# A change to a kernel

A Trainium2 kernel in Tile for eight cores. Each change is traced through the code before it is run; then its result is given, and at the end why.

## The reference

~~~python
import math
import jax, jax.numpy as jnp
from jax import lax
import numpy as np
D_MODEL = 1024
BATCH = 1
SEQ = 512
DEPTH = 1
DEC_BATCH = 1
DEC_SEQ = 512
PAST_LEN = 128
N_HEADS = 8
QK_NOPE_DIM = 128
QK_ROPE_DIM = 64
QK_HEAD_DIM = QK_NOPE_DIM + QK_ROPE_DIM
V_HEAD_DIM = 128
Q_LORA_RANK = 384
KV_LORA_RANK = 256
ATTN_WIDTH = N_HEADS * V_HEAD_DIM
CONV_WIDTH = D_MODEL
CONV_KERNEL = 31
CONV_PAD = (CONV_KERNEL - 1) // 2
ROPE_THETA = 10000.0
Q_BLOCK = 128
EPS = 1e-6
SPLIT_SIZES = (Q_LORA_RANK, KV_LORA_RANK, QK_ROPE_DIM, ATTN_WIDTH, 2 * CONV_WIDTH, CONV_WIDTH, D_MODEL, D_MODEL)
D_IN = Q_LORA_RANK + KV_LORA_RANK + QK_ROPE_DIM + ATTN_WIDTH + 2 * CONV_WIDTH + CONV_WIDTH + D_MODEL + D_MODEL
kernel_name = "hybrid_mla_conformer_gated_encoder"
def rms_norm(x, g):
    xf = x.astype(jnp.float32)
    y = xf * lax.rsqrt(jnp.mean(xf * xf, axis=-1, keepdims=True) + EPS) * g.astype(jnp.float32)
    return y.astype(x.dtype)
def layer_norm(x, g, b):
    xf = x.astype(jnp.float32)
    mu = jnp.mean(xf, axis=-1, keepdims=True)
    var = jnp.mean(jnp.square(xf - mu), axis=-1, keepdims=True)
    y = (xf - mu) * lax.rsqrt(var + EPS) * g.astype(jnp.float32) + b.astype(jnp.float32)
    return y.astype(x.dtype)
def split_columns(p):
    outs = []
    off = 0
    for n in SPLIT_SIZES:
        outs.append(p[..., off:off + n])
        off += n
    return outs
def rope_tables(seq_len, dtype):
    half = QK_ROPE_DIM // 2
    inv_freq = 1.0 / (ROPE_THETA ** (jnp.arange(half, dtype=jnp.float32) / half))
    ang = jnp.arange(seq_len, dtype=jnp.float32)[:, None] * inv_freq[None, :]
    return jnp.cos(ang).astype(dtype)[None, :, None, :], jnp.sin(ang).astype(dtype)[None, :, None, :]
def apply_rope(x, cos, sin):
    x1, x2 = x[..., :QK_ROPE_DIM // 2], x[..., QK_ROPE_DIM // 2:]
    return jnp.concatenate([x1 * cos - x2 * sin, x2 * cos + x1 * sin], axis=-1)
def blocked_attention(q, k, v):
    B, S, H, dh = q.shape
    nb = S // Q_BLOCK
    scale = 1.0 / math.sqrt(QK_HEAD_DIM)
    qb = jnp.transpose(q.reshape(B, nb, Q_BLOCK, H, dh), (1, 0, 2, 3, 4))
    def one_block(qi):
        s = jnp.einsum('bqhd,bkhd->bhqk', qi, k).astype(jnp.float32) * scale
        p = jax.nn.softmax(s, axis=-1).astype(v.dtype)
        return jnp.einsum('bhqk,bkhd->bqhd', p, v)
    o = lax.map(one_block, qb)
    return jnp.transpose(o, (1, 0, 2, 3, 4)).reshape(B, S, H * V_HEAD_DIM)
def hybrid_layer(x, norm_g, w_in, q_lora_g, w_uq, kv_lora_g, w_ukv, q_head_g, k_head_g, w_o_attn,
                 dw_kernel, dw_bias, conv_ln_g, conv_ln_b, w_pw2, w_out):
    B, S, _ = x.shape
    h = rms_norm(x, norm_g)
    proj = jnp.einsum('bsd,de->bse', h, w_in)
    c_q, c_kv, k_rope, gate_a, conv_in, gate_c, mg_a, mg_c = split_columns(proj)
    q = jnp.einsum('bsr,re->bse', rms_norm(c_q, q_lora_g), w_uq).reshape(B, S, N_HEADS, QK_HEAD_DIM)
    kv = jnp.einsum('bsr,re->bse', rms_norm(c_kv, kv_lora_g), w_ukv).reshape(B, S, N_HEADS, QK_NOPE_DIM + V_HEAD_DIM)
    k_nope, v = kv[..., :QK_NOPE_DIM], kv[..., QK_NOPE_DIM:]
    k_rope_h = jnp.broadcast_to(k_rope[:, :, None, :], (B, S, N_HEADS, QK_ROPE_DIM))
    k = jnp.concatenate([k_nope, k_rope_h], axis=-1)
    q = rms_norm(q, q_head_g)
    k = rms_norm(k, k_head_g)
    cos, sin = rope_tables(S, x.dtype)
    q = jnp.concatenate([q[..., :QK_NOPE_DIM], apply_rope(q[..., QK_NOPE_DIM:], cos, sin)], axis=-1)
    k = jnp.concatenate([k[..., :QK_NOPE_DIM], apply_rope(k[..., QK_NOPE_DIM:], cos, sin)], axis=-1)
    attn = blocked_attention(q, k, v)
    y_a = jnp.einsum('bse,ed->bsd', attn * jax.nn.silu(gate_a), w_o_attn)
    u = conv_in[..., :CONV_WIDTH] * jax.nn.sigmoid(conv_in[..., CONV_WIDTH:])
    kern = dw_kernel.astype(u.dtype)[:, None, :]
    u = lax.conv_general_dilated(u, kern, window_strides=(1,), padding=[(CONV_PAD, CONV_PAD)],
                                 dimension_numbers=('NWC', 'WIO', 'NWC'),
                                 feature_group_count=CONV_WIDTH) + dw_bias
    u = jax.nn.silu(layer_norm(u, conv_ln_g, conv_ln_b)) * jax.nn.silu(gate_c)
    y_c = jnp.einsum('bsc,cd->bsd', u, w_pw2)
    merged = jax.nn.sigmoid(mg_a) * y_a + jax.nn.sigmoid(mg_c) * y_c
    return x + jnp.einsum('bsd,de->bse', merged, w_out)
def setup_float32(seed: int = 0) -> dict:
    key = jax.random.key(0)
    ks = jax.random.split(key, 20)
    f32 = jnp.float32
    def w(k, shape, fan_in):
        return jax.random.normal(k, shape, f32) * (fan_in ** -0.5)
    def gain(k, shape):
        return 1.0 + 0.02 * jax.random.normal(k, shape, f32)
    return {
        "x_prompt": jax.random.normal(ks[0], (BATCH, SEQ, D_MODEL), f32),
        "x_sample": jax.random.normal(ks[1], (DEC_BATCH, DEC_SEQ, D_MODEL), f32),
        "norm_g": gain(ks[2], (DEPTH, D_MODEL)),
        "w_in": w(ks[3], (DEPTH, D_MODEL, D_IN), D_MODEL),
        "q_lora_g": gain(ks[4], (DEPTH, Q_LORA_RANK)),
        "w_uq": w(ks[5], (DEPTH, Q_LORA_RANK, N_HEADS * QK_HEAD_DIM), Q_LORA_RANK),
        "kv_lora_g": gain(ks[6], (DEPTH, KV_LORA_RANK)),
        "w_ukv": w(ks[7], (DEPTH, KV_LORA_RANK, N_HEADS * (QK_NOPE_DIM + V_HEAD_DIM)), KV_LORA_RANK),
        "q_head_g": gain(ks[8], (DEPTH, QK_HEAD_DIM)),
        "k_head_g": gain(ks[9], (DEPTH, QK_HEAD_DIM)),
        "w_o_attn": w(ks[10], (DEPTH, ATTN_WIDTH, D_MODEL), ATTN_WIDTH),
        "dw_kernel": w(ks[11], (DEPTH, CONV_KERNEL, CONV_WIDTH), CONV_KERNEL),
        "dw_bias": 0.02 * jax.random.normal(ks[12], (DEPTH, CONV_WIDTH), f32),
        "conv_ln_g": gain(ks[13], (DEPTH, CONV_WIDTH)),
        "conv_ln_b": 0.02 * jax.random.normal(ks[14], (DEPTH, CONV_WIDTH), f32),
        "w_pw2": w(ks[15], (DEPTH, CONV_WIDTH, D_MODEL), CONV_WIDTH),
        "w_out": w(ks[16], (DEPTH, D_MODEL, D_MODEL), D_MODEL),
    }
def reference_float32(x_prompt, x_sample, norm_g, w_in, q_lora_g, w_uq, kv_lora_g, w_ukv, q_head_g, k_head_g,
              w_o_attn, dw_kernel, dw_bias, conv_ln_g, conv_ln_b, w_pw2, w_out):
    y_prompt = x_prompt
    y_sample = x_sample
    for l in range(DEPTH):
        layer_args = (norm_g[l], w_in[l], q_lora_g[l], w_uq[l], kv_lora_g[l], w_ukv[l], q_head_g[l], k_head_g[l],
                      w_o_attn[l], dw_kernel[l], dw_bias[l], conv_ln_g[l], conv_ln_b[l], w_pw2[l], w_out[l])
        y_prompt = hybrid_layer(y_prompt, *layer_args)
        y_sample = hybrid_layer(y_sample, *layer_args)
    return (y_prompt, y_sample)
_drawn_inputs = setup_float32
def setup_float32(seed=0):
    import zlib
    import numpy as np
    out = dict(_drawn_inputs(seed))
    spreads = {}
    factors = {'norm_g': 8.0,
     'q_lora_g': 8.0,
     'kv_lora_g': 8.0,
     'q_head_g': 8.0,
     'k_head_g': 8.0,
     'dw_bias': 25.884,
     'conv_ln_g': 37.222,
     'conv_ln_b': 38.838}
    for name, (base, spread) in spreads.items():
        noise = np.random.default_rng([zlib.crc32(name.encode()), seed]).standard_normal(out[name].shape)
        drawn = base * np.exp(spread * noise) if base else spread * noise
        out[name] = __import__('jax').numpy.asarray(drawn.astype(out[name].dtype))
    for name, factor in factors.items():
        out[name] = (out[name] * factor).astype(out[name].dtype)
    return out
def setup_inputs():
    return {k: jnp.asarray(v).astype(jnp.bfloat16) for k, v in setup_float32(0).items()}
def reference(**inputs):
    out = reference_float32(**{k: v.astype(jnp.float32) for k, v in inputs.items()})
    return jax.tree.map(lambda v: v.astype(jnp.bfloat16), out)
~~~

## The kernel

This version passes the check below.

~~~python
import contextlib
import math
import numpy as np
import ml_dtypes
import concourse.bass as bass
from concourse.libnrt import PhysicalAddress, get_dma_mask_from_physical, physical_to_logical_core_id
from concourse import mybir
BF = mybir.dt.bfloat16
F32 = mybir.dt.float32
F16 = mybir.dt.float16
I32 = mybir.dt.int32
AF = mybir.ActivationFunctionType
OP = mybir.AluOpType
AX = mybir.AxisListType
ABH = ("core_a", "core_b", "hbm")
GROUPS = [list(range(8))]
EPS = 1e-6
def input_shard_spec():
    return {
        "x_prompt": (None, ABH, None),
        "x_sample": (None, ABH, None),
        "w_uq": (None, None, ABH),
        "w_ukv": (None, None, ABH),
        "dw_kernel": (None, None, ABH),
        "dw_bias": (None, ABH),
    }
def _consts():
    b = ml_dtypes.bfloat16
    mask = np.zeros((128, 32), np.float32)
    for p in range(128):
        mask[p, p % 32] = 0.5
    sel = np.zeros((32, 4, 8), np.float32)
    for s in range(4):
        for i in range(8):
            sel[4 * i + s, s, i] = 1.0
    selp = np.zeros((128, 32), np.float32)
    selp[:32] = sel.reshape(32, 32)
    cb = np.concatenate([mask, selp], axis=1).astype(b)
    half = 32
    inv = 1.0 / (10000.0 ** (np.arange(half, dtype=np.float32) / np.float32(half)))
    ang = np.arange(512, dtype=np.float32)[None, :] * inv.astype(np.float32)[:, None]
    c, s = np.cos(ang).astype(np.float32), np.sin(ang).astype(np.float32)
    ct = np.concatenate([c, c, -s, s], axis=0).astype(np.float32)
    return cb, ct
def kernel(tc, ins, outs):
    nc = tc.nc
    cb_np, ct_np = _consts()
    cb_d = nc.inline_tensor(cb_np, name="cb_const")
    ct_d = nc.inline_tensor(ct_np, name="ct_const")
    w_in = ins["w_in"]
    E = mybir.EngineType
    with tc.sbuf_pool(name="sb", bufs=1) as sb, tc.psum_pool(name="ps", bufs=8) as psp, tc.sbuf_pool(name="tf", bufs=4) as tf, tc.sbuf_pool(name="ab", bufs=3) as ab:
        with contextlib.ExitStack() as order:
            order.enter_context(tc.manual_schedule(engines={E.PE, E.SP, E.DVE, E.Activation}))
            _body(tc, nc, ins, outs, w_in, cb_d, ct_d, sb, psp, tf, ab)
def _body(tc, nc, ins, outs, w_in, cb_d, ct_d, sb, psp, tf, ab):
    def T(name, shape, dt=BF, tag=None):
        return sb.tile(shape, dt, name=name, tag=tag or name)
    def F(name, shape):
        return tf.tile(shape, F32, name=name, tag="f")
    def PS(name):
        return psp.tile([128, 512], F32, name=name, tag="b")
    mm = nc.tensor.matmul
    sp, act, dve, pool = nc.sync, nc.scalar, nc.vector, nc.gpsimd
    wz = T("wz", [128, 512], tag="junk")
    dve.memset(wz[:], 0.0)
    wps = PS("wps")
    for _ in range(10):
        mm(wps[:], lhsT=wz[:, 0:128], rhs=wz[:], start=True, stop=True)
    xt = T("xt", [128, 1024])
    sp.dma_start(out=xt[0:64, :], in_=ins["x_prompt"][0])
    act.dma_start(out=xt[64:128, :], in_=ins["x_sample"][0])
    identt = T("identt", [128, 128])
    pool.memset(identt[:], 0.0)
    pool.affine_select(out=identt[:], in_=identt[:], compare_op=OP.not_equal, fill=1.0, base=0, pattern=[[-1, 128]], channel_multiplier=1)
    ident = identt[:]
    gn = T("gn", [8, 128])
    act.dma_start(out=gn[:], in_=ins["norm_g"][0].rearrange("(c p) -> c p", p=128))
    cb = T("cb", [128, 64])
    mask = cb[:, 0:32]
    sel = cb[0:32, 32:64]
    wlat = [T(f"wlat{h}", [128, 4, 768], tag=f"R{h}") for h in range(2)]
    for h in range(4):
        sp.dma_start(
            out=wlat[h // 2][:, 2 * (h % 2) : 2 * (h % 2) + 2, 0:704],
            in_=w_in[0, h * 256 : h * 256 + 256, 0:704].rearrange("(c p) e -> p c e", p=128),
        )
    dwk = T("dwk", [32, 128])
    dve.memset(dwk[:], 0.0)
    gl = T("gl", [5, 128])
    pool.dma_start(out=gl[0:3, :], in_=ins["q_lora_g"][0].rearrange("(c p) -> c p", p=128))
    pool.dma_start(out=gl[3:5, :], in_=ins["kv_lora_g"][0].rearrange("(c p) -> c p", p=128))
    pool.dma_start(out=dwk[0:31, :], in_=ins["dw_kernel"][0])
    gr = T("gr", [2, 128])
    for i, g in enumerate(("q_head_g", "k_head_g")):
        pool.dma_start(out=gr[i : i + 1, 0:64], in_=ins[g][0][128:192].unsqueeze(0))
    gh = T("gh", [19, 128])
    for i, g in enumerate(("q_head_g", "k_head_g")):
        pool.dma_start(out=gh[i : i + 1, :], in_=ins[g][0][0:128].unsqueeze(0))
    pool.dma_start(out=gh[2:3, :], in_=ins["dw_bias"][0].rearrange("(c p) -> c p", p=128))
    pid = nc.sync.partition_id()
    def load_cols(t, col, n):
        sp.dma_start(out=t[:], in_=w_in[0, :, bass.ds(col, n)].rearrange("(c p) e -> p c e", p=128))
    wca = T("wca", [128, 8, 128])
    wcb = T("wcb", [128, 8, 128])
    load_cols(wcb, pid * 128 + 2752, 128)
    sp.dma_start(out=cb[:], in_=cb_d[:, :])
    sp.dma_start(out=gh[3:11, :], in_=ins["conv_ln_g"][0].rearrange("(c p) -> c p", p=128))
    sp.dma_start(out=gh[11:19, :], in_=ins["conv_ln_b"][0].rearrange("(c p) -> c p", p=128))
    eps1 = T("eps1", [128, 1], F32)
    dve.memset(eps1[:], EPS)
    warm = T("warm", [128, 1], F32)
    act.activation(warm[:], eps1[:], AF.Sqrt)
    ones = T("ones", [128, 128])
    dve.memset(ones[:], 1.0)
    halfm = T("halfm", [128, 128])
    dve.memset(halfm[:], 0.5)
    eps192 = T("eps192", [128, 1], F32)
    dve.memset(eps192[:], 192.0 * EPS)
    junk = T("junk2", [128, 1024], tag="sqkn")
    ssx = T("ssx", [128, 1], F32)
    ssx2 = T("ssx2", [128, 1], F32)
    act.activation(junk[:, 0:512], xt[:, 0:512], AF.Square, accum_out=ssx[:])
    dve.scalar_tensor_tensor(out=junk[:, 512:1024], in0=xt[:, 512:1024], scalar=1.0, in1=xt[:, 512:1024], op0=OP.mult, op1=OP.mult, accum_out=ssx2[:])
    ssx3 = T("ssx3", [128, 1], F32)
    dve.tensor_scalar(ssx3[:], ssx2[:], 1.0 / 1024, EPS, op0=OP.mult, op1=OP.add)
    stdx = T("stdx", [128, 1], F32)
    act.activation(stdx[:], ssx[:], AF.Sqrt, scale=1.0 / 1024, bias=ssx3[:])
    rx = T("rx", [128, 1], F32)
    dve.reciprocal(rx[:], stdx[:])
    dx = T("dx", [128, 128])
    dve.tensor_scalar(dx[:], ident, rx[:], None, op0=OP.mult)
    for h in range(2):
        act.copy(wlat[h][:, :, 704:736], wlat[h][:, :, 672:704])
        act.copy(wlat[h][:, :, 736:768], wlat[h][:, :, 640:672])
    hown = [T(f"hown{b}", [128, 2, 128]) for b in range(4)]
    hall = [T(f"hall{b}", [128, 2, 8, 128]) for b in range(4)]
    Gn = T("Gn", [128, 8], F32)
    gps = PS("gps")
    tps = [PS(f"tp{b}") for b in range(4)]
    for b in range(4):
        tp = tps[b]
        for c in range(2):
            k = 2 * b + c
            mm(tp[:, c * 128 : c * 128 + 128], lhsT=xt[:, k * 128 : k * 128 + 128], rhs=dx[:], start=True, stop=True)
        if b == 0:
            mm(gps[:, 0:8], lhsT=gn[:], rhs=ident[0:8, 0:8], start=True, stop=True)
            dve.tensor_copy(Gn[:], gps[:, 0:8])
        dve.tensor_tensor(
            out=hown[b][:], in0=tp[:, 0:256].rearrange("p (c t) -> p c t", c=2),
            in1=Gn[:, 2 * b : 2 * b + 2].unsqueeze(2).to_broadcast([128, 2, 128]), op=OP.mult)
        if b == 0:
            dve.tensor_copy(wca[0:1, 0, 0:1], hown[0][0:1, 0, 0:1])
            upad = T("upad", [128, 2, 544])
            dve.memset(upad[:], 0.0)
    load_cols(wca, pid * 128 + 1728, 128)
    with tc.collective(replica_groups=GROUPS, shared_outs=[h[:] for h in hall], sems=4, stream="h") as cc:
        incs = [cc.remote_dma_broadcast_einops(hall[b][:], hown[b][:], remote_sem=cc.sems[b], repeat="R p c t -> S p c R t") for b in range(4)]
        for b in range(4):
            cc.wait_inc(cc.sems[b], incs[b], acquire=[hall[b][:]])
    wga = T("wga", [128, 8, 128])
    wukv = T("wukv", [128, 2, 256])
    wuq = T("wuq", [128, 3, 256])
    ct = T("ct", [128, 512], F32)
    wgc = T("wgc", [128, 8, 128])
    wmg = [T(f"wmg{k}", [128, 8, 128]) for k in range(2)]
    dve.tensor_copy(wga[0:1, 0, 0:1], hown[3][0:1, 0, 0:1])
    load_cols(wga, pid * 128 + 704, 128)
    sp.dma_start(out=wukv[:], in_=ins["w_ukv"][0].rearrange("(c p) e -> p c e", p=128))
    glp = PS("glp")
    lq, lk, stL = PS("lq"), PS("lk"), PS("stL")
    sqL = T("sqL", [128, 5, 128])
    dve.tensor_copy(gr[:, 64:96], gr[:, 32:64])
    dve.tensor_copy(gr[:, 96:128], gr[:, 0:32])
    stdL = T("stdL", [128, 2, 128], F32)
    rL = T("rL", [128, 2, 128], F32)
    lat = [T("latk", [128, 3, 128]), T("latq", [128, 3, 128])]
    la = [T("lak", [128, 8, 3, 128], tag="R2"), T("laq", [128, 8, 3, 128], tag="R3")]
    def latmm(pt, base, h):
        for c in range(4 * h, 4 * h + 4):
            for b in range(3):
                mm(pt[:, b * 128 : b * 128 + 128],
                   lhsT=wlat[h][:, c % 4, base + b * 128 : base + b * 128 + 128],
                   rhs=hown[c // 2][:, c % 2, :], start=c == 0 and b == 0, stop=c == 7 and b == 2)
    latmm(lk, 384, 0)
    latmm(lq, 0, 0)
    latmm(lk, 384, 1)
    act.activation(sqL[:, 3:5, :], lk[:, 0:256], AF.Square)
    act.copy(lat[0][:, 2, :], lk[:, 256:384])
    latmm(lq, 0, 1)
    mm(glp[:, 0:5], lhsT=gl[:], rhs=ident[0:5, 0:5], start=True, stop=True)
    GL = T("GL", [128, 5], F32)
    dve.tensor_copy(GL[:], glp[:, 0:5])
    act.activation(sqL[:, 0:3, :], lq[:, 0:384], AF.Square)
    for b in range(2):
        mm(stL[:, 128:256], lhsT=ones[:], rhs=sqL[:, 3 + b, :], start=b == 0, stop=b == 1)
    act.activation(stdL[:, 1, :], stL[:, 128:256], AF.Sqrt, scale=1.0 / 256, bias=eps1[:])
    dve.reciprocal(rL[:, 1, :], stdL[:, 1, :])
    for b in range(2):
        dve.scalar_tensor_tensor(
            out=lat[0][:, b, :], in0=lk[:, b * 128 : b * 128 + 128], scalar=GL[:, 3 + b : 4 + b],
            in1=rL[:, 1, :], op0=OP.mult, op1=OP.mult)
    dve.tensor_copy(wuq[0:1, 0, 0:1], lat[0][0:1, 0, 0:1])
    sp.dma_start(out=wuq[:, :, 0:192], in_=ins["w_uq"][0].rearrange("(c p) e -> p c e", p=128))
    pa = [PS(f"pa{h}") for h in range(2)]
    pb = [PS(f"pb{h}") for h in range(2)]
    def convmm(b, ws=(0, 1)):
        for i in ws:
            w, pp = ((wcb, pb), (wca, pa))[i]
            for c in (2 * b, 2 * b + 1):
                for h in range(2):
                    mm(pp[h][:], lhsT=w[:, c, :], rhs=hall[b][:, c % 2, 4 * h : 4 * h + 4, :], start=c == 0, stop=c == 7)
    convmm(0, (0,))
    for b in range(3):
        mm(stL[:, 0:128], lhsT=ones[:], rhs=sqL[:, b, :], start=b == 0, stop=b == 2)
    kps = PS("kps")
    mm(kps[:, 32:34], lhsT=gr[:], rhs=ident[0:2, 0:2], start=True, stop=True)
    mm(kps[:, 64:83], lhsT=gh[:], rhs=ident[0:19, 0:19], start=True, stop=True)
    GR = T("GR", [128, 2], F32)
    dve.tensor_copy(GR[:], kps[:, 32:34])
    GH = T("GH", [128, 19], F32)
    dve.tensor_copy(GH[:], kps[:, 64:83])
    gqk = T("gqk", [128, 1], F32)
    dve.tensor_mul(gqk[:], GH[:, 0:1], GH[:, 1:2])
    bias_c = GH[:, 2:3]
    dve.tensor_scalar(GH[:, 3:19], GH[:, 3:19], 0.25, None, op0=OP.mult)
    kpt = PS("kpt")
    for s in range(4):
        for j in range(4):
            mm(kpt[32 * s : 32 * s + 32, j * 8 : j * 8 + 8], lhsT=dwk[:, 32 * j : 32 * j + 32], rhs=sel[:, s * 8 : s * 8 + 8],
               start=True, stop=True, tile_position=(0, 32 * s))
    kcol = T("kcol", [128, 32])
    dve.tensor_copy(kcol[:], kpt[:, 0:32])
    convmm(0, (1,))
    act.activation(stdL[:, 0, :], stL[:, 0:128], AF.Sqrt, scale=1.0 / 384, bias=eps1[:])
    dve.reciprocal(rL[:, 0, :], stdL[:, 0, :])
    for b in range(3):
        dve.scalar_tensor_tensor(
            out=lat[1][:, b, :], in0=lq[:, b * 128 : b * 128 + 128], scalar=GL[:, b : b + 1],
            in1=rL[:, 0, :], op0=OP.mult, op1=OP.mult)
    f2 = lambda ap: ap.rearrange("p b t -> p (b t)")
    with tc.collective(replica_groups=GROUPS, shared_outs=[t[:] for t in la], sems=2, stream="lat") as cc:
        incs = [cc.remote_dma_broadcast_einops(
            la[i][:].rearrange("p r b t -> p r (b t)"), f2(lat[i][:]), remote_sem=cc.sems[i], repeat="R p f -> S p R f") for i in range(2)]
        for i in range(2):
            cc.wait_inc(cc.sems[i], incs[i], acquire=[la[i][:]])
    convmm(1)
    convmm(2)
    dve.tensor_copy(ct[0:1, 0:1], hown[3][0:1, 0, 0:1])
    sp.dma_start(out=ct[:], in_=ct_d[:, :])
    Wt = T("Wt", [128, 32, 32])
    dve.tensor_tensor(
        out=Wt[:], in0=kcol[:].unsqueeze(2).to_broadcast([128, 32, 32]),
        in1=mask.unsqueeze(1).to_broadcast([128, 32, 32]), op=OP.mult)
    convmm(3)
    tb = F("tb", [128, 2, 512])
    for h in range(2):
        act.activation(tb[:, h, :], pb[h][:], AF.Tanh, scale=0.5)
    v4 = lambda ap, s: ap.rearrange("p (r s t) -> p r s t", r=4, s=2)[:, :, s, :]
    for s in range(2):
        for h in range(2):
            dve.scalar_tensor_tensor(
                out=upad[:, s, 15 + 256 * h : 15 + 256 * h + 256].rearrange("p (r t) -> p r t", r=4),
                in0=v4(tb[:, h, :], s), scalar=1.0, in1=v4(pa[h][:], s), op0=OP.add, op1=OP.mult)
    U = T("U", [128, 4, 2, 540])
    for j in range(4):
        for s in range(4):
            eng = sp if s < 2 else pool
            eng.dma_start(out=U[32 * s : 32 * s + 32, j, :, :], in_=upad[32 * j : 32 * j + 32, :, s : s + 540])
    Tq = T("Tq", [128, 512], F32)
    Tk = T("Tk", [128, 512], F32)
    ga = T("ga", [128, 1024])
    pg = [PS(f"pg{h}") for h in range(2)]
    def gamm(h, cs=range(8)):
        for c in cs:
            mm(pg[h][:], lhsT=wga[:, c, :], rhs=hall[c // 2][:, c % 2, 4 * h : 4 * h + 4, :], start=c == 0, stop=c == 7)
    tga = F("tga", [128, 2, 512])
    def gatn(h):
        act.activation(tga[:, h, :], pg[h][:], AF.Tanh, scale=0.5)
    def gael(h):
        dve.scalar_tensor_tensor(out=ga[:, h * 512 : h * 512 + 512], in0=tga[:, h, :], scalar=1.0, in1=pg[h][:], op0=OP.add, op1=OP.mult)
    gamm(0)
    gcs = T("gcs", [128, 8, 128])
    gc = T("gc", [128, 8, 128])
    mgs = T("mgs", [128, 8, 2, 128], F16)
    mg = T("mg", [128, 8, 2, 128], F16)
    gp = {}
    def gmm(w, key, h, cs):
        if (key, h) not in gp:
            gp[(key, h)] = PS(f"pm{key}_{h}")
        for c in cs:
            mm(gp[(key, h)][:], lhsT=w[:, c, :], rhs=hall[c // 2][:, c % 2, 4 * h : 4 * h + 4, :], start=c == 0, stop=c == 7)
    def gcunit(h):
        gmm(wgc, "c", h, range(8))
        pp = gp[("c", h)]
        t = ab.tile([128, 512], F32, name="gt", tag="gt")
        act.activation(t[:], pp[:], AF.Tanh, scale=0.5)
        if h:
            att_s(2)
            ln1()
            ln2(0)
            ln2(1)
            return t, pp
        gcel(h, t, pp)
    def gcel(h, t, pp):
        dve.scalar_tensor_tensor(out=f2(gcs[:, 4 * h : 4 * h + 4, :]), in0=t[:], scalar=1.0, in1=pp[:], op0=OP.add, op1=OP.mult)
    def mghalf(n):
        k, h, q = n // 4, n // 2 % 2, n % 2
        gmm(wmg[k], f"m{k}", h, range(4 * q, 4 * q + 4))
    def mga(n):
        k, h = n // 2, n % 2
        act.activation(mgs[:, 4 * h : 4 * h + 4, k, :], gp[(f"m{k}", h)][:].rearrange("p (r t) -> p r t", r=4), AF.Tanh, scale=0.5)
    def gcsend():
        with tc.collective(replica_groups=GROUPS, shared_outs=[gc[:]], sems=1, stream="gc") as cc:
            n = cc.remote_dma_broadcast_einops(gc[:], gcs[:], remote_sem=cc.sems[0], rearrange="R p S f -> S p R f")
            cc.wait_inc(cc.sems[0], n, acquire=[gc[:]])
    def mgsend():
        with tc.collective(replica_groups=GROUPS, shared_outs=[mg[:]], sems=1, stream="mg") as cc:
            n = cc.remote_dma_broadcast_einops(
                mg[:].rearrange("p r b t -> p r (b t)"), mgs[:].rearrange("p r b t -> p r (b t)"),
                remote_sem=cc.sems[0], rearrange="R p S f -> S p R f")
            cc.wait_inc(cc.sems[0], n, acquire=[mg[:]])
    cvs = T("cvs", [128, 8, 2, 64])
    cvr = T("cvr", [128, 8, 128])
    cvp = {}
    def dwconv(s, ts=range(8)):
        if s not in cvp:
            cvp[s] = PS(f"cv{s}")
        cv = cvp[s]
        for i in ts:
            for j in range(4):
                mm(cv[32 * j : 32 * j + 32, :], lhsT=Wt[:, j * 8 + i, :], rhs=U[:, j, s, 4 * i : 4 * i + 512],
                   start=i == 0, stop=i == 7, tile_position=(0, 32 * j))
        if 7 not in ts:
            return
        dve.tensor_scalar(cvs[:, :, s, :], cv[:].rearrange("p (r t) -> p r t", r=8), bias_c, None, op0=OP.add)
    def cvsend():
        with tc.collective(replica_groups=GROUPS, shared_outs=[cvr[:]], sems=1, stream="cv") as cc:
            n = cc.remote_dma_broadcast_einops(
                cvr[:], cvs[:].rearrange("p r s t -> p r (s t)"), remote_sem=cc.sems[0], rearrange="R p S f -> S p R f")
            cc.wait_inc(cc.sems[0], n, acquire=[cvr[:]])
    kn = T("kn", [128, 2, 512])
    kr = T("kr", [128, 2, 512])
    qn = T("qn", [128, 2, 512])
    qr = T("qr", [128, 2, 512])
    V = T("V", [128, 2, 4, 128])
    kA = T("kA", [128, 2, 512])
    kAs = T("kAs", [128, 2, 512])
    rks = T("rks", [128, 8], F32)
    rkd = nc.dram_tensor("rk_scratch", [1024], F32, kind="Internal")
    sqkr = T("sqkr", [128, 2, 512])
    sqkn = T("sqkn", [128, 2, 512])
    sqq = T("sqq", [128, 2, 512])
    sqr = T("sqr", [128, 2, 512])
    rk = F("rk", [128, 2, 512])
    v3 = lambda ap: ap.rearrange("p (r t) -> p r t", r=8)
    lkv = lambda b, s: la[0][:, :, b, s * 64 : s * 64 + 64]
    lqv = lambda b, s: la[1][:, :, b, s * 64 : s * 64 + 64]
    for s in range(2):
        act.activation(v3(sqkr[:, s, :]), lkv(2, s), AF.Square)
    gatn(0)
    gael(0)
    pk = {}
    qs = PS("qs")
    for s in range(2):
        pk[s] = PS(f"pk{s}")
        for c in range(2):
            mm(v3(pk[s][:]), lhsT=wukv[:, c, 0:128], rhs=lkv(c, s), start=c == 0, stop=c == 1)
        act.activation(sqkn[:, s, :], pk[s][:], AF.Square)
    dve.tensor_copy(wuq[:, :, 192:224], wuq[:, :, 160:192])
    dve.tensor_copy(wuq[:, :, 224:256], wuq[:, :, 128:160])
    dve.tensor_scalar(Tk[:], ct[:], GR[:, 1:2], None, op0=OP.mult)
    dve.tensor_scalar(Tq[:], ct[:], GR[:, 0:1], None, op0=OP.mult)
    gamm(1, range(4))
    def qmm(s):
        pq = PS(f"pq{s}")
        for c in range(3):
            mm(v3(pq[:]), lhsT=wuq[:, c, 0:128], rhs=lqv(c, s), start=c == 0, stop=c == 2)
        act.activation(sqq[:, s, :], pq[:], AF.Square)
        act.activation(qn[:, s, :], pq[:], AF.Copy, scale=gqk[:])
        pqr = PS(f"pqr{s}")
        for c in range(3):
            mm(v3(pqr[:]), lhsT=wuq[:, c, 128:256], rhs=lqv(c, s), start=c == 0, stop=c == 2)
        act.activation(sqr[:, s, :], pqr[:], AF.Square)
        dve.tensor_tensor(out=qr[:, s, :], in0=pqr[:], in1=Tq[:], op=OP.mult)
    def stats(base, sa, sbb):
        for s in range(2):
            for b in range(4):
                col = base + s * 4 + b
                mm(qs[:, col : col + 1], lhsT=sa[:, s, b * 128 : b * 128 + 128], rhs=ones[:, 0:1], start=True, stop=False)
                mm(qs[:, col : col + 1], lhsT=sbb[:, s, b * 128 : b * 128 + 128], rhs=halfm[:, 0:1], start=False, stop=True)
    ss8 = T("ss8", [128, 16], F32)
    rst8 = T("rst8", [128, 16], F32)
    u8 = T("u8", [128, 16], F32)
    sclq = rst8[:, 0:8]
    def newton8(o):
        v, r, u = ss8[:, o : o + 8], rst8[:, o : o + 8], u8[:, o : o + 8]
        dve.tensor_scalar(v, qs[:, o : o + 8], 192.0 * EPS, None, op0=OP.add)
        dve.tensor_scalar(r.bitcast(I32), v.bitcast(I32), -0.5, 1597463007.0, op0=OP.mult, op1=OP.add)
        for _ in range(2):
            dve.scalar_tensor_tensor(out=u, in0=r, scalar=-0.5, in1=v, op0=OP.mult, op1=OP.mult)
            dve.tensor_mul(u, u, r)
            dve.scalar_tensor_tensor(out=r, in0=u, scalar=1.5, in1=r, op0=OP.add, op1=OP.mult)
    R192 = math.sqrt(192.0)
    stats(8, sqkn, sqkr)
    gamm(1, range(4, 8))
    gatn(1)
    newton8(8)
    dve.tensor_scalar(rks[:], rst8[:, 8:16], R192, None, op0=OP.mult)
    sp.dma_start(out=rkd[:].rearrange("(b t) -> t b", t=128), in_=rks[:])
    def kAmul(s):
        dve.tensor_tensor(out=v3(kA[:, s, :]), in0=lkv(2, s), in1=v3(Tk[:]), op=OP.mult)
        for h in range(2):
            sp.dma_start(out=kAs[64 * h : 64 * h + 64, s, :], in_=kA[64 * (1 - h) : 64 * (1 - h) + 64, s, :])
    kAmul(0)
    kAmul(1)
    for s in range(2):
        sp.dma_start(out=rk[:, s, :], in_=rkd[512 * s : 512 * s + 512].unsqueeze(0).to_broadcast([128, 512]))
    load_cols(wgc, pid * 128 + 3776, 128)
    for k in range(2):
        load_cols(wmg[k], pid * 128 + 4800 + 1024 * k, 128)
    qmm(0)
    gael(1)
    qmm(1)
    def kfin(s):
        dve.tensor_add(kA[:, s, :], kA[:, s, :], kAs[:, s, :])
        dve.tensor_tensor(out=kn[:, s, :], in0=pk[s][:], in1=rk[:, s, :], op=OP.mult)
        dve.tensor_tensor(out=kr[:, s, :], in0=kA[:, s, :], in1=rk[:, s, :], op=OP.mult)
    def vmm(s):
        pv = PS(f"pv{s}")
        for kc in range(4):
            for c in range(2):
                for h in range(2):
                    mm(pv[64 * h : 64 * h + 64, kc * 128 : kc * 128 + 128], lhsT=la[0][:, 2 * kc + h, c, s * 64 : s * 64 + 64],
                       rhs=wukv[:, c, 128:256], start=c == 0, stop=c == 1, tile_position=(0, 64 * h))
        act.copy(V[:, s, :, :], pv[:])
    ats = [T(f"ats{s}", [128, 8, 64]) for s in range(2)]
    PTt, Pt, St, dgt, smt, nbt = {}, {}, {}, {}, {}, {}
    def att_s(i):
        s, b = divmod(i, 4)
        St[i] = S = PS(f"S{i}")
        mm(S[:], lhsT=qn[:, s, b * 128 : b * 128 + 128], rhs=kn[:, s, :], start=True, stop=False)
        mm(S[:], lhsT=qr[:, s, b * 128 : b * 128 + 128], rhs=kr[:, s, :], start=False, stop=True)
        mx = ab.tile([128, 1], F32, name="mx", tag="mx")
        dve.reduce_max(mx[:], S[:], axis=AX.X)
        nb = ab.tile([128, 1], F32, name="nb", tag="nb")
        dve.tensor_scalar(nb[:], mx[:], sclq[:, i : i + 1], -1.0, op0=OP.mult, op1=OP.mult)
        nbt[i] = nb
    def att_e(i):
        S, nb = St[i], nbt[i]
        P = ab.tile([128, 512], BF, name="P", tag="P")
        sm = ab.tile([128, 1], F32, name="sm", tag="sm")
        act.activation(P[:], S[:], AF.Exp, bias=nb[:], scale=sclq[:, i : i + 1], accum_out=sm[:])
        Pt[i], smt[i] = P, sm
    def att_d(i):
        rs = ab.tile([128, 1], F32, name="rs", tag="rs")
        dve.reciprocal(rs[:], smt[i][:])
        dg = ab.tile([128, 128], BF, name="dg", tag="dg")
        dve.tensor_scalar(dg[:], ident, rs[:], 0.5, op0=OP.mult, op1=OP.mult)
        dgt[i] = dg
    def att_t(i, eng):
        s, b = divmod(i, 4)
        if b == 0:
            PTt[s] = T(f"PT{s}", [128, 4, 512], tag=("PT0", "U")[s])
        pt = PS(f"pt{i}")
        for kc in range(4):
            mm(pt[:, kc * 128 : kc * 128 + 128], lhsT=Pt[i][:, kc * 128 : kc * 128 + 128], rhs=dgt[i][:], start=True, stop=True)
        o, ii = PTt[s][:, :, b * 128 : b * 128 + 128], pt[:].rearrange("p (k q) -> p k q", k=4)
        if eng is act:
            act.copy(o, ii)
        else:
            dve.tensor_copy(o, ii)
    def att_v(s):
        po = PS(f"po{s}")
        for kc in range(4):
            mm(po[:], lhsT=V[:, s, kc, :], rhs=PTt[s][:, kc, :], start=kc == 0, stop=kc == 3)
        return po
    def att_o(s, po):
        dve.tensor_tensor(
            out=ats[s][:], in0=po[:].rearrange("p (r t) -> p r t", r=8),
            in1=ga[:].rearrange("p (r s t) -> p r s t", r=8, s=2)[:, :, s, :], op=OP.mult)
    kfin(0)
    dwconv(0, range(0, 3))
    stats(0, sqq, sqr)
    newton8(0)
    dwconv(0, range(3, 8))
    dwconv(1)
    cvsend()
    vmm(0)
    att_s(0)
    att_e(0)
    wpw = T("wpw", [128, 8, 1024])
    wo = T("wo", [128, 8, 1024])
    wout = [T(f"wout{b}", [128, 2, 1024], tag=f"R{b}") for b in range(4)]
    def late(t, name, flag):
        for h in range(2):
            dve.tensor_copy(t[0:1, 4 * h, 0:1], flag)
        for h in range(2):
            sp.dma_start(out=t[:, 4 * h : 4 * h + 4, :], in_=ins[name][0, h * 512 : h * 512 + 512, :].rearrange("(c p) e -> p c e", p=128))
    late(wpw, "w_pw2", cvs[0:1, 0, 1, 0:1])
    xc = T("xc", [128, 8, 128], tag="sqkn")
    z = T("z", [128, 8, 128], tag="sqq")
    zw = T("zw", [128, 1024], tag="sqr")
    cvo = T("cvo", [128, 8, 128], tag="sqkr")
    mex = T("mex", [128, 256])
    sqc = T("sqc", [128, 8, 128], tag="junk")
    lns = T("lns", [128, 6], F32)
    lhl = T("lhl", [128, 2])
    zt = F("zt", [128, 8, 128])
    st = {}
    def ln0():
        act.activation(sqc[:], cvr[:], AF.Square)
    def ln1():
        st["pln"] = pln = PS("pln")
        for k, t in enumerate((cvr, sqc)):
            for r in range(8):
                mm(pln[:, k : k + 1], lhsT=t[:, r, :], rhs=ones[:, 0:1], start=r == 0, stop=r == 7)
    def ln2(part):
        pln = st["pln"]
        mean, nv, y, u = [lns[:, k : k + 1] for k in range(4)]
        if part == 0:
            dve.tensor_scalar(mean, pln[:, 0:1], 1.0 / 1024, None, op0=OP.mult)
            dve.scalar_tensor_tensor(out=nv, in0=mean, scalar=0.5, in1=mean, op0=OP.mult, op1=OP.mult)
            dve.scalar_tensor_tensor(out=nv, in0=pln[:, 1:2], scalar=-0.5 / 1024, in1=nv, op0=OP.mult, op1=OP.add)
        elif part == 1:
            dve.tensor_copy(lhl[:, 0:1], mean)
            dve.tensor_scalar(nv, nv, 0.0, -0.5 * EPS, op0=OP.min, op1=OP.add)
            dve.tensor_scalar(y.bitcast(I32), nv.bitcast(I32), -0.5, 519526879.0, op0=OP.mult, op1=OP.add)
        else:
            o = lhl[:, 1:2] if part == 3 else y
            dve.scalar_tensor_tensor(out=u, in0=y, scalar=y, in1=nv, op0=OP.mult, op1=OP.mult)
            dve.scalar_tensor_tensor(out=o, in0=u, scalar=1.5, in1=y, op0=OP.add, op1=OP.mult)
    def ln3():
        plb = PS("plb")
        for k in range(2):
            mm(plb[:, k * 128 : k * 128 + 128], lhsT=lhl[:, k : k + 1].to_broadcast([128, 128]), rhs=ident, start=True, stop=True)
        dve.tensor_copy(mex[:], plb[:, 0:256])
    def ln4(k):
        dve.tensor_tensor(out=xc[:], in0=(cvr, xc)[k][:], in1=mex[:, k * 128 : k * 128 + 128].unsqueeze(1).to_broadcast([128, 8, 128]), op=(OP.subtract, OP.mult)[k])
    def ln5(rs):
        for r in rs:
            (pool if r >= 5 else dve).tensor_scalar(z[:, r, :], xc[:, r, :], GH[:, 3 + r : 4 + r], GH[:, 11 + r : 12 + r], op0=OP.mult, op1=OP.add)
    def ln5b(h):
        act.activation(zt[:, 4 * h : 4 * h + 4, :], z[:, 4 * h : 4 * h + 4, :], AF.Tanh, scale=2.0)
    def ln6():
        dve.scalar_tensor_tensor(out=zw[:], in0=f2(zt[:]), scalar=1.0, in1=f2(z[:]), op0=OP.add, op1=OP.mult)
    def ln7():
        dve.tensor_tensor(out=f2(cvo[:]), in0=zw[:], in1=f2(gc[:]), op=OP.mult)
    t1 = T("t1", [128, 8, 128], F32)
    atr = [T(f"atr{s}", [128, 8, 64]) for s in range(2)]
    merged = [T(f"merged{s}", [128, 8, 64]) for s in range(2)]
    xres = [T(f"xres{s}", [128, 512]) for s in range(2)]
    yct = {}
    def yc(hb, ms=range(4)):
        if hb not in yct:
            yct[hb] = PS(f"yc{hb}")
        yp = yct[hb]
        for m in ms:
            mb = hb * 4 + m
            for c in range(8):
                mm(yp[:, m * 128 : m * 128 + 128], lhsT=wpw[:, c, mb * 128 : mb * 128 + 128], rhs=cvo[:, c, :], start=c == 0, stop=c == 7)
        if 3 not in ms:
            return
        dve.scalar_tensor_tensor(
            out=t1[:, 4 * hb : 4 * hb + 4, :], in0=mg[:, 4 * hb : 4 * hb + 4, 1, :], scalar=1.0,
            in1=yp[:].rearrange("p (m t) -> p m t", m=4), op0=OP.add, op1=OP.mult)
    def atsend(s):
        with tc.collective(replica_groups=GROUPS, shared_outs=[atr[s][:]], sems=1, stream=f"at{s}") as cc:
            n = cc.remote_dma_broadcast_einops(
                atr[s][:], ats[s][:], remote_sem=cc.sems[0], rearrange="R p S f -> S p R f")
            cc.wait_inc(cc.sems[0], n, acquire=[atr[s][:]])
    def ya(s, hbs=range(2)):
        for hb in hbs:
            t2 = F("t2", [128, 4, 64])
            n = 2 if s and hb else 4
            for m in range(0, 4, n):
                yp = PS(f"ya{s}{hb}{m}")
                for i in range(n):
                    mb = hb * 4 + m + i
                    for c in range(8):
                        mm(yp[:, i * 64 : i * 64 + 64], lhsT=wo[:, c, mb * 128 : mb * 128 + 128], rhs=atr[s][:, c, :], start=c == 0, stop=c == 7)
                dve.scalar_tensor_tensor(
                    out=t2[:, m : m + n, :], in0=mg[:, 4 * hb + m : 4 * hb + m + n, 0, s * 64 : s * 64 + 64], scalar=1.0,
                    in1=yp[:, 0 : n * 64].rearrange("p (m t) -> p m t", m=n), op0=OP.add, op1=OP.mult)
                dve.tensor_add(merged[s][:, 4 * hb + m : 4 * hb + m + n, :], t1[:, 4 * hb + m : 4 * hb + m + n, s * 64 : s * 64 + 64], t2[:, m : m + n, :])
    fin = [[T(f"fin{s}{n}", [128, 256]) for n in range(2)] for s in range(2)]
    fall = [[T(f"fall{s}{n}", [128, 8, 256], tag=f"hall{2 * s + n}") for n in range(2)] for s in range(2)]
    fps = {}
    def outmm(s, n, q):
        if (s, n) not in fps:
            fps[(s, n)] = PS(f"fp{s}{n}")
        fp = fps[(s, n)]
        for c in range(4 * q, 4 * q + 4):
            for h in range(2):
                mm(fp[64 * h : 64 * h + 64, 0:256], lhsT=merged[s][:, c, :], rhs=wout[c // 2][:, c % 2, h * 512 + n * 256 : h * 512 + n * 256 + 256],
                   start=c == 0, stop=c == 7, tile_position=(0, 64 * h))
        if q:
            dve.scalar_tensor_tensor(out=fin[s][n][:], in0=fp[:, 0:256], scalar=0.5, in1=xres[s][:, n * 256 : n * 256 + 256], op0=OP.mult, op1=OP.add)
    def outsend():
        pieces = [(s, n) for s in range(2) for n in range(2)]
        flat = [fall[s][n][:] for s, n in pieces]
        with tc.collective(replica_groups=GROUPS, shared_outs=flat, sems=4, stream="out") as cc:
            for arm in tc.SwitchCoreId([mybir.EngineType.Pool, mybir.EngineType.SP, mybir.EngineType.Activation], n=256):
                phys = int(arm) % 128
                me = arm.logical % 8
                chip = {physical_to_logical_core_id(p, arm.node_id_4): p for p in range(phys - phys % 8, phys - phys % 8 + 8)}
                root = chip[arm.logical - me]
                dst = PhysicalAddress.from_phys(root, node_id=arm.node_id_4)
                if me:
                    for k, (s, n) in enumerate(pieces):
                        cc.remote_dma(
                            fall[s][n][:, me, :], fin[s][n][:], remote_sem=cc.sems[k], pid=dst.pnc, routing_id=dst.rid,
                            dma_engine_mask=get_dma_mask_from_physical(phys, root))
                else:
                    cc.wait_entry_barrier(synchronizes=flat)
                    total = sum(get_dma_mask_from_physical(p, root).bit_count() for p in chip.values() if p != root)
                    for k, (s, n) in enumerate(pieces):
                        cc.wait_inc(cc.sems[k], total, acquire=[fall[s][n][:]])
                    for s, n in pieces:
                        rows = outs[s][0].rearrange("(r t) d -> t r d", t=64)
                        for h in range(2):
                            cols = slice(h * 512 + n * 256, h * 512 + n * 256 + 256)
                            pool.dma_start(out=rows[:, 0, cols], in_=fin[s][n][h * 64 : h * 64 + 64, :])
                            (act if s and h else sp).dma_start(out=rows[:, 1:8, cols], in_=fall[s][n][h * 64 : h * 64 + 64, 1:8, :])
    att_s(1)
    att_e(1)
    att_d(0)
    att_d(1)
    gcunit(0)
    kfin(1)
    vmm(1)
    ln0()
    def step(i, hook=None):
        if i + 1 < 8:
            att_d(i + 1)
        if i + 2 < 8:
            att_s(i + 2)
        if hook:
            hook()
        att_t(i, act)
        if i + 2 < 8:
            att_e(i + 2)
    gc1 = gcunit(1)
    att_t(0, act)
    att_e(2)
    def loadwout(b, flag):
        dve.tensor_copy(wout[b][0:1, 0, 0:1], flag)
        sp.dma_start(out=wout[b][:], in_=ins["w_out"][0, b * 256 : b * 256 + 256, :].rearrange("(c p) e -> p c e", p=128))
    mghalf(0)
    def h1():
        ln2(2)
        gcel(1, *gc1)
        ln2(3)
    step(1, h1)
    gcsend()
    late(wo, "w_o_attn", gcs[0:1, 7, 0:1])
    mghalf(1)
    step(2)
    mga(0)
    mghalf(2)
    ln3()
    ln4(0)
    step(3, lambda: ln4(1))
    ln5(range(0, 8))
    loadwout(0, mgs[0:1, 0, 0, 0:1])
    loadwout(1, mgs[0:1, 0, 0, 0:1])
    mghalf(3)
    mga(1)
    mghalf(4)
    po0 = att_v(0)
    ln5b(0)
    ln5b(1)
    def h4():
        ln6()
        ln7()
        att_o(0, po0)
    step(4, h4)
    atsend(0)
    mghalf(5)
    mga(2)
    att_d(6)
    att_s(7)
    att_t(5, act)
    att_e(7)
    mghalf(6)
    mghalf(7)
    mga(3)
    yc(0, (0, 1))
    step(6)
    mgsend()
    loadwout(2, mgs[0:1, 7, 1, 0:1])
    loadwout(3, mgs[0:1, 7, 1, 0:1])
    for s in range(2):
        dve.tensor_copy(xres[s][0:1, 0:1], mgs[0:1, 7, 1, 0:1])
        for h in range(2):
            sp.dma_start(out=xres[s][64 * h : 64 * h + 64, :], in_=ins[("x_prompt", "x_sample")[s]][0, :, h * 512 : h * 512 + 512])
    yc(0, (2, 3))
    yc(1)
    step(7)
    ya(0, (0,))
    att_o(1, att_v(1))
    atsend(1)
    ya(0, (1,))
    outmm(0, 0, 0)
    outmm(0, 1, 0)
    outmm(0, 0, 1)
    outmm(0, 1, 1)
    ya(1)
    outmm(1, 0, 0)
    outmm(1, 0, 1)
    outmm(1, 1, 0)
    outmm(1, 1, 1)
    outsend()
~~~

## The check

Each version is built for the chip and then run in the instruction-level simulator with its race detector on. The run must end, and the outputs must be finite and agree with the reference within bounds. A version can fail by a data race, a semaphore race, a deadlock, NaN or inf, wrong values, a read of memory that it has not written, or a refusal by the build. The simulator fills memory that was never written with NaN and refuses most reads of bytes that still belong to an earlier tile. Tile gives a tile its slot at its first write; tiles of one tag take their slots in the order in which the code first writes them, while other ready work may be reordered; a deadlock over slots is found when the kernel is built.

## Change 1, to the kernel above

~~~diff
--- before.py
+++ after.py
@@ -216,6 +216,9 @@
     kps = PS("kps")
     mm(kps[:, 32:34], lhsT=gr[:], rhs=ident[0:2, 0:2], start=True, stop=True)
     mm(kps[:, 64:83], lhsT=gh[:], rhs=ident[0:19, 0:19], start=True, stop=True)
+    mm(kps[:, 96:128], lhsT=dwk[:], rhs=ident[0:32, 0:32], start=True, stop=True)
+    taps = T("taps", [128, 3], F32)
+    dve.tensor_scalar(taps[:], kps[:, 124:127], 0.5, None, op0=OP.mult)
     GR = T("GR", [128, 2], F32)
     dve.tensor_copy(GR[:], kps[:, 32:34])
     GH = T("GH", [128, 19], F32)
@@ -263,10 +266,19 @@
                 out=upad[:, s, 15 + 256 * h : 15 + 256 * h + 256].rearrange("p (r t) -> p r t", r=4),
                 in0=v4(tb[:, h, :], s), scalar=1.0, in1=v4(pa[h][:], s), op0=OP.add, op1=OP.mult)
     U = T("U", [128, 4, 2, 540])
+    ckv = T("ckv", [128, 2, 2, 512])
+    pool.tensor_copy(ckv[:, 0, :, :].rearrange("p b (r t) -> p b r t", r=8), la[0][:, :, 0:2, 0:64].rearrange("p r b t -> p b r t"))
     for j in range(4):
         for s in range(4):
             eng = sp if s < 2 else pool
             eng.dma_start(out=U[32 * s : 32 * s + 32, j, :, :], in_=upad[32 * j : 32 * j + 32, :, s : s + 540])
+    prod = [T(f"prod{s}", [128, 3, 512], F32, tag=f"R{s}") for s in range(2)]
+    acc = T("acc", [128, 2, 512], F32, tag="t1")
+    def tap(s, k):
+        act.activation(prod[s][:, k, :], upad[:, s, 28 + k : 540 + k], AF.Copy, scale=taps[:, k : k + 1])
+    def tapsum(s):
+        pool.tensor_add(acc[:, s, :], prod[s][:, 0, :], prod[s][:, 1, :])
+        pool.tensor_add(acc[:, s, :], acc[:, s, :], prod[s][:, 2, :])
     Tq = T("Tq", [128, 512], F32)
     Tk = T("Tk", [128, 512], F32)
     ga = T("ga", [128, 1024])
@@ -323,17 +335,19 @@
     cvs = T("cvs", [128, 8, 2, 64])
     cvr = T("cvr", [128, 8, 128])
     cvp = {}
-    def dwconv(s, ts=range(8)):
+    def dwconv(s, ts=range(7)):
         if s not in cvp:
             cvp[s] = PS(f"cv{s}")
         cv = cvp[s]
         for i in ts:
             for j in range(4):
                 mm(cv[32 * j : 32 * j + 32, :], lhsT=Wt[:, j * 8 + i, :], rhs=U[:, j, s, 4 * i : 4 * i + 512],
-                   start=i == 0, stop=i == 7, tile_position=(0, 32 * j))
-        if 7 not in ts:
+                   start=i == 0, stop=i == 6, tile_position=(0, 32 * j))
+        if 6 not in ts:
             return
-        dve.tensor_scalar(cvs[:, :, s, :], cv[:].rearrange("p (r t) -> p r t", r=8), bias_c, None, op0=OP.add)
+        dve.scalar_tensor_tensor(
+            out=cvs[:, :, s, :], in0=cv[:].rearrange("p (r t) -> p r t", r=8), scalar=bias_c,
+            in1=acc[:, s, :].rearrange("p (r t) -> p r t", r=8), op0=OP.add, op1=OP.add)
     def cvsend():
         with tc.collective(replica_groups=GROUPS, shared_outs=[cvr[:]], sems=1, stream="cv") as cc:
             n = cc.remote_dma_broadcast_einops(
@@ -358,6 +372,7 @@
     lqv = lambda b, s: la[1][:, :, b, s * 64 : s * 64 + 64]
     for s in range(2):
         act.activation(v3(sqkr[:, s, :]), lkv(2, s), AF.Square)
+    tap(0, 0)
     gatn(0)
     gael(0)
     pk = {}
@@ -367,6 +382,10 @@
         for c in range(2):
             mm(v3(pk[s][:]), lhsT=wukv[:, c, 0:128], rhs=lkv(c, s), start=c == 0, stop=c == 1)
         act.activation(sqkn[:, s, :], pk[s][:], AF.Square)
+    tap(0, 1)
+    tap(0, 2)
+    tap(1, 0)
+    tapsum(0)
     dve.tensor_copy(wuq[:, :, 192:224], wuq[:, :, 160:192])
     dve.tensor_copy(wuq[:, :, 224:256], wuq[:, :, 128:160])
     dve.tensor_scalar(Tk[:], ct[:], GR[:, 1:2], None, op0=OP.mult)
@@ -422,6 +441,10 @@
     qmm(0)
     gael(1)
     qmm(1)
+    tap(1, 1)
+    tap(1, 2)
+    tapsum(1)
+    pool.tensor_copy(ckv[:, 1, :, :].rearrange("p b (r t) -> p b r t", r=8), la[0][:, :, 0:2, 64:128].rearrange("p r b t -> p b r t"))
     def kfin(s):
         dve.tensor_add(kA[:, s, :], kA[:, s, :], kAs[:, s, :])
         dve.tensor_tensor(out=kn[:, s, :], in0=pk[s][:], in1=rk[:, s, :], op=OP.mult)
@@ -430,9 +453,8 @@
         pv = PS(f"pv{s}")
         for kc in range(4):
             for c in range(2):
-                for h in range(2):
-                    mm(pv[64 * h : 64 * h + 64, kc * 128 : kc * 128 + 128], lhsT=la[0][:, 2 * kc + h, c, s * 64 : s * 64 + 64],
-                       rhs=wukv[:, c, 128:256], start=c == 0, stop=c == 1, tile_position=(0, 64 * h))
+                mm(pv[:, kc * 128 : kc * 128 + 128], lhsT=ckv[:, s, c, kc * 128 : kc * 128 + 128],
+                   rhs=wukv[:, c, 128:256], start=c == 0, stop=c == 1)
         act.copy(V[:, s, :, :], pv[:])
     ats = [T(f"ats{s}", [128, 8, 64]) for s in range(2)]
     PTt, Pt, St, dgt, smt, nbt = {}, {}, {}, {}, {}, {}
@@ -461,7 +483,7 @@
     def att_t(i, eng):
         s, b = divmod(i, 4)
         if b == 0:
-            PTt[s] = T(f"PT{s}", [128, 4, 512], tag=("PT0", "U")[s])
+            PTt[s] = T(f"PT{s}", [128, 4, 512], tag=("ckv", "U")[s])
         pt = PS(f"pt{i}")
         for kc in range(4):
             mm(pt[:, kc * 128 : kc * 128 + 128], lhsT=Pt[i][:, kc * 128 : kc * 128 + 128], rhs=dgt[i][:], start=True, stop=True)
@@ -483,7 +505,7 @@
     dwconv(0, range(0, 3))
     stats(0, sqq, sqr)
     newton8(0)
-    dwconv(0, range(3, 8))
+    dwconv(0, range(3, 7))
     dwconv(1)
     cvsend()
     vmm(0)
~~~

### Trace

1. Hunks in order.
 - After `kps`: a third matmul into columns 96:128, a new tile `taps` [128,3] F32, and a DVE scale by 0.5.
 - After `U`: `ckv` [128,2,2,512] bf16, a Pool copy of `la[0]` for s=0, `prod[s]` on tags R0/R1, `acc` on tag t1, and helpers `tap` and `tapsum`.
 - `dwconv`: seven steps, with stop at 6; the evacuation adds `acc`.
 - `tap`/`tapsum` calls on Activation and Pool, in two places, and a second `ckv` copy for s=1.
 - `vmm`: one 128-wide matmul replaces two 64-wide tiles.
 - `PT0` moves to tag ckv, and the second `dwconv(0, ...)` call becomes `range(3, 7)`.

2. Does the new `kps` matmul destroy the columns beside it? `mm(kps[:, 96:128], lhsT=dwk[:], rhs=ident[0:32, 0:32])` has K=32, M=128, N=32 and yields the transpose of `dwk`: partition = channel, column 96+k = tap k. Its start flag clears the accumulate bits of the whole bank, but the Trainium skill's PSUM page says that the data stays. Columns 32:34 and 64:83 are finished single matmuls, so nothing later accumulates on them. All three matmuls use row position 0 and are queued before any DVE read. `dwk` is memset over all 32 rows, then rows 0:31 are loaded, so row 31 is zero and written. Columns 124:127 are taps 28, 29, 30. All needed bytes exist.

3. Are the right taps removed from the PE? `sel[4 * i + s, s, i] = 1.0` puts tap 4i+s at `kcol[32s+c, 8j+i]`. `U` row 32s+c holds `upad[32j+c, :, s : s + 540]`, so step i multiplies tap 4i+s by `upad` at t+4i+s.
 - i=0: taps 0..3.
 - i=3: taps 12..15.
 - i=6: taps 24..27, reading `U` columns 24:536 of 540.
 The dropped i=7 held taps 28..31, where 31 is zero. `tap(s, k)` reads `upad[:, s, 28 + k : 540 + k]`: k=0 gives 28:540 and k=2 gives 30:542, inside 544 and each 512 long. The margins come from the full memset. The 0.5 in `taps` matches the 0.5 in `mask`, which halves tanh+1. The 31 taps each occur once.

4. Do the flags and returns of `dwconv` agree? `dwconv(0, range(0, 3))` opens with start at i=0 and returns, since 6 is absent. `range(3, 7)` closes at 6 and evacuates. `dwconv(1)` uses 0..6. The evacuation has one PSUM input (`cv`), one SBUF input (`acc`) and a [128,1] F32 scalar; both tensor views are [128,8,64], as is the output. `acc` is fp32, and the only rounding is into `cvs`, as before.

5. Who writes `acc` before it is read? `tapsum(s)` writes product 0 + product 1 and then adds product 2, both on Pool. The calls stand after taps (0,0..2) for s=0 and after (1,0..2) for s=1, both earlier in the code than `kfin(0)` and the dwconv calls. Tile tracks the Activation-to-Pool and Pool-to-DVE dependencies. The in-place add stays within the same partitions, hence within one Q7 core; the cross-core caution in the GPSIMD page does not apply, and Tile tracks that dependency too. All Pool operands are SBUF.

6. Slots. R0 and R1: `wlat` is 4*768*2 = 6144 bytes; `prod` is 3*512*4 = 6144; `wout` is 4096. First-write order is wlat, prod, wout. The last `wlat` readers are the `latmm` matmuls, before the lat collective; `prod0` is first written by `tap(0, 0)`, after that collective. `wout[0]` and `wout[1]` are first written after `step(3, ...)`, by when `tapsum` is long queued. Tag t1: `acc` is 4096 bytes, as is `t1`; `t1` is first written at the end of `yc(0, (2, 3))`, after both evacuations on the same DVE queue. Could one of these waits close a cycle? DVE at `dwconv(1)` waits for `tapsum(1)`, which waits for `tap(1, 2)`. Ahead of that on Activation stand the `qmm(1)` reads, whose PE and DVE inputs are all coded before dwconv. PE needs a PSUM slot only from tiles evacuated by that earlier work. Every edge points back in code order, so no cycle forms.

7. Is the Pool queue a trap, since Pool is outside `manual_schedule(engines={E.PE, E.SP, E.DVE, E.Activation})`? Its work may be reordered, but only among ready instructions. The first `ckv` copy waits on the `la[0]` acquire and the Pool-issued `U` DMAs on `upad`; neither produces the other's input. The cv, gc and later collectives need Pool results only from earlier code. Reordering costs time alone.

8. Layout of `ckv`. The source `la[0][:, :, 0:2, 0:64]` is [128,8,2,64], rearranged to [128,2,8,64]; the destination view is the same shape. Steps lie within a partition and there are three free dims, within the 4-D tensor layout the SBUF page describes. Position kc*128+m of the 512 is rank r = 2kc + m//64, token m%64. The old code put rank 2kc+h at output partitions 64h onward, which is the same. For kc=3: ranks 6 and 7, positions 384:512. Each kc group runs c=0 then c=1 before the next start, so a later bit clear finds no open sum. M=128 removes the tile position without changing rows. s=0 and s=1 halves are both written before `vmm(0)` and `vmm(1)`.

9. Does `PT0` overwrite live `ckv`? Both are 4*512*2 = 4096 bytes. `PT0` is first written by `att_t(0, act)`, after `vmm(1)` in code and on PE, so the release of `ckv` hangs on work already queued. Later, `wout[2]` on R2 must wait for the Pool copies of `la[0]`, which Tile sees as readers. SBUF growth is essentially `taps`, 12 bytes before padding, because tag PT0 disappears.

10. Activation legality: `AF.Copy` with a [128,1] F32 scale, bf16 input and F32 output, all in SBUF; `func(scale*in+bias)` with zero bias is the product. The neighbours are Square and Tanh, and Copy is among the fillers the ScalarE page says every set contains, so no wrong table is read.

11. Weighing: no fault of order, value, slot or legality was found. The riskiest new access is DVE reading `acc[:, 1, :]` late from Pool; `tapsum(1)`, coded before the dwconv calls, closes it. Second is `PT0` over `ckv`, closed by `vmm(1)` standing before `att_t(0, act)`. The forecast is that the version passes, with leftover doubt on how the builder takes the three-free-dim Pool copy.

Verdict before the run: it passes the check (chance of passing: 88 in 100).

### Result

The version passed the check.

## Why change 1 passed

A near version gave wrong values:

~~~text
AssertionError: relative error 2.420849e-01 > 2e-2
assert 0.24208485496065382 < 0.02
~~~

From that version to this one:

~~~diff
--- before.py
+++ after.py
@@ -219,5 +219,5 @@
     mm(kps[:, 96:128], lhsT=dwk[:], rhs=ident[0:32, 0:32], start=True, stop=True)
     taps = T("taps", [128, 3], F32)
-    dve.tensor_copy(taps[:], kps[:, 124:127])
+    dve.tensor_scalar(taps[:], kps[:, 124:127], 0.5, None, op0=OP.mult)
     GR = T("GR", [128, 2], F32)
     dve.tensor_copy(GR[:], kps[:, 32:34])
~~~

The change takes three taps off the PE and adds them from Activation and Pool, so both paths must carry the same factor. Upstream, `upad` holds `(tanh + 1) * pa`, twice the sigmoid gate's product. The PE path halves it through `mask[p, p % 32] = 0.5` inside `Wt`. The new path reads `dwk` through `ident`, which applies no factor, so the halving must come from `dve.tensor_scalar(taps[:], kps[:, 124:127], 0.5, None, op0=OP.mult)`.

The near version had `dve.tensor_copy(taps[:], kps[:, 124:127])` there. Taps 28, 29 and 30 then entered `acc` at double weight while taps 0 to 27 kept theirs, and `out=cvs[:, :, s, :]` summed the two. Everything stayed finite, ordered and written, so the comparison was what failed: `0.24208485496065382 < 0.02`. The layer norm after it rescales the whole sum and cannot undo a weight that is wrong on three taps only.

The rule comes from the code: a term moved to another path must keep every constant of the old path. The coverage also holds: the PE's steps 0 to 6 give taps 0 to 27, and `upad[:, s, 28 + k : 540 + k]` gives 28 to 30.

On a chip. No chip run of this version is shown, and a pass in the simulator leaves that open.

The trace in hindsight. The forecast was right. Step 3 decided it: it counted the 31 taps and tied the 0.5 in `taps` to the 0.5 in `mask`, and that 0.5 is exactly what the near version lacked.

Step 1 is false in "in two places": the diff puts the `tap`/`tapsum` calls in three places, `tap(0, 0)` before `gatn(0)`, then `tap(0, 1)` to `tapsum(0)` after the `pk` loop, then `tap(1, 1)` to `tapsum(1)` after `qmm(1)`. Nothing later rests on that count. Step 4's "the only rounding is into `cvs`" holds for rounding to bf16, since `prod` and `acc` are F32. 

Step 7 leaned on a general claim about Pool's reordering, and step 11 left open how the builder takes the three-free-dim Pool copy. The pass settles that the build accepts that copy and that no slot cycle forms in this build.

To carry over. When some terms of a sum move from a matmul path to another engine, list every constant folded into the old path's weights, here the 0.5 in `mask`, and check that the new path applies each one once and that the two index ranges cover all terms without overlap.
